# A change to a kernel

A Trainium2 kernel in Tile for eight cores. Each change is traced through the code before it is run; then its result is given, and at the end why.

## The inputs

From the reference program:

~~~python
D_MODEL = 1024
BATCH = 1
SEQ = 512
DEPTH = 2
N_A = DEPTH // 2
N_B = DEPTH - N_A
POOL_WINDOWS = (2, 4, 8, 16)
POOL_GROUPS = len(POOL_WINDOWS)
GC = D_MODEL // POOL_GROUPS
N_HEADS = 16
HEAD_DIM = D_MODEL // N_HEADS
D_FF = 4 * D_MODEL
Q_BLOCK = 128
EPS = 1e-6
kernel_name = "yoco_pool_stickbreak_trunk"
_drawn_inputs = setup_float32
def setup_float32(seed: int = 0) -> dict:
    key = jax.random.key(0)
    ks = jax.random.split(key, 16)
    D, HD = D_MODEL, N_HEADS * HEAD_DIM
    nrm = lambda k, shape, fan_in: jax.random.normal(k, shape, jnp.float32) * (fan_in ** -0.5)
    gain = lambda k, shape: 1.0 + 0.05 * jax.random.normal(k, shape, jnp.float32)
    return {
        "x": jax.random.normal(ks[0], (BATCH, SEQ, D), jnp.float32),
        "pool_w": nrm(ks[1], (N_A, POOL_GROUPS, GC, GC), GC),
        "pool_scale": 0.5 + jax.random.uniform(ks[2], (N_A, D), jnp.float32),
        "w_q": nrm(ks[3], (N_B, D, HD), D),
        "w_kv": nrm(ks[4], (D, 2 * HD), D),
        "kv_norm_g": gain(ks[5], (D,)),
        "w_o": nrm(ks[6], (N_B, HD, D), HD),
        "w_up": nrm(ks[7], (DEPTH, D, D_FF), D),
        "w_down": nrm(ks[8], (DEPTH, D_FF, D), D_FF),
        "mix_pre_g": gain(ks[9], (DEPTH, D)),
        "mix_post_g": gain(ks[10], (DEPTH, D)),
        "mlp_pre_g": gain(ks[11], (DEPTH, D)),
        "mlp_post_g": gain(ks[12], (DEPTH, D)),
    }
def setup_float32(seed=0):
    import zlib
    import numpy as np
    out = dict(_drawn_inputs(seed))
    spreads = {}
    factors = {}
    for name, (base, spread) in spreads.items():
        noise = np.random.default_rng([zlib.crc32(name.encode()), seed]).standard_normal(out[name].shape)
        drawn = base * np.exp(spread * noise) if base else spread * noise
        out[name] = __import__('jax').numpy.asarray(drawn.astype(out[name].dtype))
    for name, factor in factors.items():
        out[name] = (out[name] * factor).astype(out[name].dtype)
    return out
def setup_inputs():
    return {k: jnp.asarray(v).astype(jnp.bfloat16) for k, v in setup_float32(0).items()}
~~~

## The kernel

This version passes the check below.

~~~python
import ml_dtypes
import numpy as np
import concourse.bass as bass
from concourse import mybir
from concourse.expressions_rust import smax
BF = mybir.dt.bfloat16
F32 = mybir.dt.float32
ACTF = mybir.ActivationFunctionType
ALU = mybir.AluOpType
AX = ("core_a", "core_b", "hbm")
D, S, TC, NC = 1024, 512, 16, 4
EPS = 1e-6
NEG = -1e30
WINDOWS = (2, 4, 8, 16)
def input_shard_spec():
    return {
        "w_q": (None, None, AX),
        "w_o": (None, AX, None),
        "w_up": (None, None, AX),
        "w_down": (None, AX, None),
    }
def _band_table():
    tab = np.zeros((8, 128, 5, 64), np.float32)
    for r in range(8):
        for c in range(NC):
            start = max(16 * r - 16, 0) if c == 0 else 128 * c + 16 * r - 16
            for i in range(TC):
                t = 128 * c + 16 * r + i
                col = c * 16 + i
                for g, w in enumerate(WINDOWS):
                    n = min(t + 1, w)
                    for s in range(t - n + 1, t + 1):
                        tab[r, c * 32 + s - start, g, col] += 1.0 / n
                    tab[r, c * 32 + t - start, g, col] -= 1.0
                tab[r, c * 32 + t - start, 4, col] = 1.0
    return tab.reshape(8, 128, 320).astype(ml_dtypes.bfloat16)
def _const_table():
    c = np.zeros((128, 5, 128), np.float32)
    k = np.arange(128)[:, None]
    m = np.arange(128)[None, :]
    c[:, 0] = k == m
    c[:, 1] = 1.0
    c[:, 2] = -1.0 * (k > m)
    c[:, 3] = -1.0
    c[:, 4] = np.where(k < m, 0.0, NEG)
    return c.reshape(128, 640).astype(ml_dtypes.bfloat16)
class Buf:
    def __init__(self, pool, shape, dtype, name, bufs=None):
        self.pool, self.shape, self.dtype, self.name, self.bufs = pool, shape, dtype, name, bufs
        self.tile, self.acc, self.users = None, [], []
        self.psum = name in ("mm", "z", "r", "o", "sm")
    @property
    def t(self):
        if self.tile is None:
            self.tile = self.pool.tile(self.shape, self.dtype, name=self.name, tag=self.name, bufs=self.bufs)
        return self.tile
class Op:
    def __init__(self, alts, g, rel, late, bias, lat):
        self.alts, self.g, self.rel, self.late, self.bias = alts, g, rel, late, bias
        self.lat = LAT[alts[0][0]] if lat is None else lat
        self.deps, self.bufs, self.succ = set(), [], []
        self.start = self.end = self.ins = None
LAT = {"PE": 0.2, "ACT": 0.14, "DVE": 0.14, "POOL": 0.15, "DMA": 0.3}
PRIO_TABLE = {
    'attn': {0: 262.12, 1: 245.47, 2: 163.06, 3: 108.19},
    'b1': {0: 319.92, 1: 330.75, 2: 396.75, 3: -208.66},
    'b1n': {0: 42.22, 1: 262.99, 2: 481.58, 3: 194.81},
    'b2': {0: 511.55, 1: 93.47, 2: 189.86, 3: 155.47},
    'dn0': {0: 127.38, 1: 77.16, 2: 36.48, 3: -79.14},
    'dn1': {0: -204.91, 1: -118.32, 2: -140.28, 3: 391.07},
    'dn2': {0: 172.22, 1: -88.77, 2: 79.67, 3: 3.08},
    'fin': {0: -85.89, 1: -183.91, 2: -23.16, 3: 226.93},
    'foldkv_norm_g0128': {0: -328.04},
    'foldmix_pre_g1128': {0: -55.11},
    'foldmlp_pre_g0512': {0: -50.18},
    'foldmlp_pre_g1512': {0: -112.38},
    'load': {0: -429.31, 1: -135.58},
    'n0': {0: -32.47, 1: -49.03, 2: -410.31, 3: -650.87},
    'pre': {0: -148.61, 1: -73.36, 2: -144.77, 3: -226.64},
    'qkv': {0: -185.91, 1: -86.66, 2: -215.15, 3: 137.90},
    'up0': {0: -111.20, 1: 297.41, 2: 63.38, 3: 63.99},
    'up1': {0: 137.01, 1: 618.85, 2: 67.84, 3: 59.15},
}
PRIO = {(st, c): v for st, row in PRIO_TABLE.items() for c, v in row.items()}
JOINT = ((("fin", 0), ("fin", 1)),)
class Sched:
    def __init__(self):
        self.ops, self.c, self.stage = [], 0, "n0"
    def at(self, stage, c):
        self.stage, self.c = stage, c
    def op(self, alts, r=(), w=(), rel=0.0, late=0.0, bias=0.0, lat=None):
        o = Op(alts, (self.stage, self.c), rel, late, bias, lat)
        for wr, lst in ((False, r), (True, w)):
            for k in lst:
                b, sub = k if isinstance(k, tuple) else (k, None)
                for s2, o2, w2 in b.acc:
                    both_pe = alts[0][0] == o2.alts[0][0] == "PE"
                    if o2 is not o and ((wr or w2) and (sub is None or s2 is None or sub == s2) or (b.psum and not both_pe)):
                        o.deps.add(o2)
                b.acc.append((sub, o, wr))
                if b not in o.bufs:
                    o.bufs.append(b)
                    b.users.append(o)
        self.ops.append(o)
        return o
    def prepare(self):
        for i, o in enumerate(self.ops):
            o.i = i
            for d in o.deps:
                d.succ.append(o)
            o.ring = [b for b in o.bufs if b.bufs]
        for o in reversed(self.ops):
            o.cp = min(a[1] for a in o.alts) + max((o.lat + s.late + s.cp for s in o.succ), default=0.0)
    def run(self, prio):
        for o in self.ops:
            o.end, o.left, o.t0 = None, len(o.deps), o.rel
            o.p = o.cp + o.bias + prio.get(o.g, 4.0 * (NC - 1 - o.g[1]) + (8.0 if o.g == ("n0", 0) else 0.0))
            for b in o.ring:
                b.live = False
        free = {e: 0.0 for e in LAT}
        rings = {}
        order = []
        ready = [o for o in self.ops if o.left == 0]
        while ready:
            best = None
            for o in ready:
                t0, ok = o.t0, True
                for b in o.ring:
                    if not b.live:
                        ring = rings.setdefault((id(b.pool), b.name), [])
                        if len(ring) >= b.bufs:
                            for u in ring[-b.bufs].users:
                                if u.end is None:
                                    ok = False
                                    break
                                if u.end + u.lat > t0:
                                    t0 = u.end + u.lat
                            if not ok:
                                break
                if not ok:
                    continue
                for eng, dur, fn in o.alts:
                    st = max(t0, free[eng])
                    key = (int(st * 10), -o.p, st + dur, o.i)
                    if best is None or key < best[0]:
                        best = (key, o, eng, st, dur, fn)
            assert best is not None, "no op can run"
            _, o, eng, st, dur, fn = best
            o.eng, o.start, o.end, o.fn = eng, st, st + dur, fn
            free[eng] = o.end
            for b in o.ring:
                if not b.live:
                    b.live = True
                    rings.setdefault((id(b.pool), b.name), []).append(b)
            ready.remove(o)
            order.append(o)
            for s in o.succ:
                s.left -= 1
                same = eng == "PE" and s.alts[0][0] == "PE"
                s.t0 = max(s.t0, o.end + (0.0 if same else o.lat) + s.late)
                if s.left == 0:
                    ready.append(s)
        assert len(order) == len(self.ops)
        order.sort(key=lambda o: o.start)
        self.makespan = max(o.end for o in order)
        return order
def _group_table():
    t = np.arange(64) // 4
    return (t[:, None] == t[None, :]).astype(np.float32)
def kernel(tc, ins, outs):
    nc = tc.nc
    PE, DVE, ACT, POOL, SP = nc.tensor, nc.vector, nc.scalar, nc.gpsimd, nc.sync
    out = outs[0]
    band_d = nc.inline_tensor(_band_table(), name="bandtab")
    const_d = nc.inline_tensor(_const_table(), name="consttab")
    group_d = nc.inline_tensor(_group_table(), name="grouptab")
    with (
        tc.sbuf_pool(name="const", bufs=1) as cp,
        tc.sbuf_pool(name="work", bufs=2) as wp,
        tc.psum_pool(name="pmm", bufs=3) as pmm,
        tc.psum_pool(name="pz", bufs=2) as pz,
        tc.psum_pool(name="pr", bufs=1) as pr,
        tc.psum_pool(name="po", bufs=1) as po,
        tc.psum_pool(name="psm", bufs=1) as psm,
    ):
        S = Sched()
        op = S.op
        def const(shape, dtype, name):
            return Buf(cp, shape, dtype, name)
        def work(shape, dtype, name, bufs=4):
            return Buf(wp, shape, dtype, name, 1 if name.endswith("48") else bufs)
        def pe(n, cols, fn, **k):
            return op([("PE", n * max(0.027, cols * 0.000515), fn)], **k)
        def act(n, fn, psum=False, **k):
            return op([("ACT", (0.05 if psum else 0.09) + n / 1200, fn)], **k)
        def dve(n, fn, rate=1, **k):
            return op([("DVE", 0.07 + n / 960 / rate, fn)], **k)
        def copy(n, out_, in_, **k):
            return op([
                ("ACT", 0.05 + n / 1200, lambda: ACT.copy(out_(), in_())),
                ("DVE", 0.07 + n / 960, lambda: DVE.tensor_copy(out_(), in_())),
            ], **k)
        pid = SP.partition_id()
        xh = const([128, D], BF, "xh")
        tab = const([128, 5, 64], BF, "tab")
        rb = const([128, 5, 64], BF, "rb")
        cst = const([128, 5, 128], BF, "cst")
        graw = const([80, 128], BF, "graw")
        poolw = const([128, 4, 2, 256], BF, "poolw")
        x2d = ins["x"][0]
        SP.dma_start(out=xh.t[32:96, :], in_=x2d[bass.ds(pid * 16 + 112, 256), :].rearrange("(c r) d -> c r d", r=128)[:, 0:32, :])
        SP.dma_start(out=xh.t[96:128, :], in_=x2d[bass.ds(pid * 16 + 368, 32), :])
        SP.dma_start(out=xh.t[0:32, :], in_=x2d[bass.ds(smax(pid * 16 - 16, 0), 32), :])
        SP.dma_start(out=tab.t[:], in_=band_d[bass.ds(pid, 1), :, :].rearrange("o k (g t) -> (o k) g t", g=5))
        row = 0
        gidx = {}
        POOL.dma_start(out=cst.t[:, 0:1, :], in_=const_d[:, 0:128].rearrange("p (a b) -> p a b", a=1))
        for i, (nm, n) in enumerate((("mix_pre_g", 2), ("pool_scale", 1), ("mix_post_g", 2), ("mlp_pre_g", 2), ("mlp_post_g", 2), ("kv_norm_g", 1))):
            src = ins[nm][:, :] if nm != "kv_norm_g" else ins[nm][:].unsqueeze(0)
            (ACT if i in (0, 1, 5) else POOL).dma_start(out=graw.t[row:row + 8 * n, :], in_=src.rearrange("l (k p) -> (l k) p", p=128))
            for l in range(n):
                gidx[nm, l] = row // 8 + l
            row += 8 * n
        ACT.preload_act_table_set("natural_log_exp_and_others")
        for g in range(4):
            SP.dma_start(out=poolw.t[:, g, :, :], in_=ins["pool_w"][0, g].rearrange("(k p) d -> p k d", p=128))
        for b, tm in ((xh, 4.55), (tab, 5.0), (graw, 5.3)):
            op([("DMA", 0.0, None)], w=[b], rel=tm - 0.3)
        op([("DMA", 0.0, None)], w=[(cst, 0)], rel=4.0)
        for g in range(4):
            op([("DMA", 0.0, None)], w=[(poolw, 2 * g), (poolw, 2 * g + 1)], rel=5.25 + 0.4 * g)
        wup = [const([128, 8, 512], BF, f"wup{l}") for l in range(2)]
        wdn = [const([128, 4, 1024], BF, f"wdn{l}") for l in range(2)]
        wq = const([128, 8, 128], BF, "wq")
        wk = const([128, 8, 128], BF, "wk")
        wv = const([128, 8, 128], BF, "wv")
        wo = const([128, 1024], BF, "wo")
        grp = const([64, 64], F32, "grp")
        gtok = const([64, 256], BF, "gtok")
        last_pe = []
        def gated(mk, t, early):
            def go():
                on = None
                if not early:
                    for o in last_pe:
                        if o.end <= S.now - 1.3:
                            on = o
                    x = S.exch
                    if x is not None:
                        src = max((d for d in x.deps if d.ins is not None), key=lambda d: d.end, default=None)
                        if src is not None and (on is None or src.end > on.end):
                            on = src
                d = mk()
                if on is not None:
                    tc.add_manual_dep(d.ins, on.ins.ins.name, mybir.DependencyInfo(mybir.DependencyClass.Sync, mybir.DependencyReason.DATA), reason="weights follow exchanges")
            return go
        def load(b, sub, mk, t, dur, early=False):
            op([("DMA", dur, gated(mk, t, early))], w=[b] if sub is None else [(b, k) for k in sub], rel=t, bias=0.0 if early else -10.0, lat=0.9)
        def up_src(l, i):
            return ins["w_up"][l].rearrange("(k p) f -> p k f", p=128)[:, 2 * i:2 * i + 2, :]
        def dn_src(l, i):
            return ins["w_down"][l].rearrange("(k p) f -> p k f", p=128)[:, i:i + 1, :]
        kvv = ins["w_kv"][:, :].rearrange("(k p) f -> p k f", p=128)
        def ld_up(l, t, early=False):
            for i in range(4):
                load(wup[l], (2 * i, 2 * i + 1), lambda i=i: SP.dma_start(out=wup[l].t[:, 2 * i:2 * i + 2, :], in_=up_src(l, i)), t, 0.79, early)
        def ld_dn(l, t, early=()):
            for i in range(4):
                load(wdn[l], (i,), lambda i=i: SP.dma_start(out=wdn[l].t[:, i:i + 1, :], in_=dn_src(l, i)), t if i in early or not early else 11.0, 0.79, i in early)
        ident, ntri, nones, mneg = (cst.t[:, i, :] for i in (0, 2, 3, 4))
        ones = cp.tile([128, 128], BF, name="ones")[:]
        zeros = cp.tile([128, 128], BF, name="zeros")[:]
        epst = cp.tile([128, 1], F32, name="epst")
        kz = [const([128, 2, 128], BF, f"kz{c}") for c in range(NC)]
        vz = [const([128, 384], BF, f"vz{c}") for c in range(NC)]
        qs = [const([128, 128], BF, f"qs{c}") for c in range(NC)]
        DVE.memset(zeros, 0.0)
        DVE.memset(epst[:], EPS)
        DVE.memset(ones, 1.0)
        ocol = cp.tile([128, 1], BF, name="ocol")[:]
        DVE.memset(ocol, 1.0 / 128)
        for c in range(NC):
            DVE.memset(kz[c].t[:], 0.0)
            DVE.memset(vz[c].t[:], 0.0)
        def hall(n):
            return [const([128, 8, 8, TC], BF, f"{n}{c}") for c in range(NC)]
        ag_dst = [hall(f"agd{s}_") for s in range(3)]
        rs_src = [hall(f"rss{s}_") for s in range(2)]
        rs_src.append(rs_src[0])
        rs_dst = [hall(f"rsd{s}_") for s in range(3)]
        rg = [const([128, 8, TC], BF, f"rg{c}") for c in range(NC)]
        fin = [const([64, 8, 256], BF, f"fin{c}") for c in range(NC)]
        fo = [const([64, 256], BF, f"fo{c}") for c in range(NC)]
        xt = [const([64, 256], BF, f"xt{c}") for c in range(NC)]
        shared = [b.t[:] for grp in (*ag_dst, *rs_dst) for b in grp] + [b.t[:] for b in fin + rg]
        gT = const([128, 10, 8], F32, "gT")
        def gcol(nm, l, dt):
            return gT.t[:, gidx[nm, l], dt:dt + 1]
        def gain(nm, l, n):
            return gT.t[:, gidx[nm, l], :].unsqueeze(2).broadcast_to([128, 8, n])
        joint, outs_ = {}, []
        def exchange(dst, sub, dst_ap, src, src_ap, kb, srcs=None, **pat):
            key = next((k for k in JOINT if (S.stage, S.c) in k), None)
            if key:
                joint.setdefault(key, [0, None, 0, []])[0] += 1
            def go():
                j = joint[key] if key else [1, None, 0, []]
                if j[1] is None:
                    j[1] = next(S.sems)
                j[2] += S.cc.remote_dma_broadcast_einops(dst_ap(), src_ap(), remote_sem=j[1], **pat)
                j[3].append(dst_ap())
                if len(j[3]) == j[0]:
                    S.cc.wait_inc(j[1], j[2], acquire=j[3])
            e = op([("DMA", kb / 351.0, go)], r=srcs or ([src] if sub is None else [(src, sub)]), w=[(dst, sub)], late=0.5)
            e.is_exch = True
        def fold8(sq, n):
            part = work([128, n], BF, f"part{n}", 2)
            def red():
                with nc.allow_low_precision("partial sums of squares"):
                    return DVE.tensor_reduce(part.t[:], sq.t[:].rearrange("p d t -> p t d"), mybir.AxisListType.X, ALU.add)
            dve(8 * n, red, r=[sq], w=[part])
            return part
        def sumsq(sq, n, lhs=None, E=None, pre=True):
            part = fold8(sq, n) if pre else None
            sps = Buf(psm, [128, n], F32, "sm", 1)
            def go():
                if E is not None:
                    PE.matmul(sps.t[:], lhsT=ones, rhs=E[0].t[:, E[1]], start=True, stop=False)
                if pre:
                    return PE.matmul(sps.t[:], lhsT=ones, rhs=part.t[:], start=E is None, stop=True)
                for dt in range(8):
                    m = PE.matmul(sps.t[:], lhsT=ones if lhs is None else lhs.t[:, dt, :], rhs=sq.t[:, dt, :], start=dt == 0 and E is None, stop=dt == 7)
                return m
            pe((1 if pre else 8) + (E is not None), n, go, r=[part if pre else sq] + ([lhs] if lhs else []) + ([E[0]] if E else []), w=[sps])
            return sps
        def rsq(src, n, direct=False, dt=F32):
            ln, r = work([128, n], F32, f"ln{n}"), work([128, n], dt, f"rr{n}" if dt == F32 else "rb")
            if direct:
                act(n, lambda: ACT.activation(ln.t[:], src.t[:], ACTF.Ln, scale=1.0 / D), r=[src], w=[ln])
            else:
                act(n, lambda: ACT.activation(ln.t[:], src.t[:], ACTF.Ln, bias=epst[:], scale=1.0 / D), r=[src], w=[ln])
            act(n, lambda: ACT.activation(r.t[:], ln.t[:], ACTF.Exp, scale=-0.5), r=[ln], w=[r])
            return r
        def bc(r, n):
            return r.t[:].unsqueeze(1).broadcast_to([128, 8, n])
        def square(m, mk, n, **k):
            sq = work([128, 8, n], BF, f"sq{n}")
            act(8 * n, lambda: ACT.activation(sq.t[:], m(), ACTF.Square), True, r=[mk], w=[sq], **k)
            return sq
        def post(m, mk, g, gk, n, E=None, lhs=None, rel=0.0):
            q, t = work([128, 8, n], F32, f"q{n}"), work([128, 8, n], F32, f"t{n}")
            sq = square(m, mk, n, rel=rel)
            dve(8 * n, lambda: DVE.tensor_tensor(q.t[:], m(), g(), ALU.mult), r=[mk, gk], w=[q], rel=rel + 1.1)
            r = rsq(sumsq(sq, n, lhs, E, lhs is None), n, E is not None)
            for k, c in enumerate(cuts(n)):
                dve(8 * (c.stop - c.start), lambda c=c: DVE.tensor_tensor(t.t[:, :, c], q.t[:, :, c], bc(r, n)[:, :, c], ALU.mult), r=[q, r], w=[(t, k)], bias=-3.0 * k)
            return t
        def cuts(n):
            return [slice(0, 16), slice(16, n)] if n > 16 else [slice(0, n)]
        def epsterm(h, n, k=1):
            sq, v, E = work([128, 8, n], BF, f"sqe{n}"), work([128, n], F32, f"ve{n}"), work([128, k * n], BF, f"E{k}_{n}", 4)
            act(8 * n, lambda: ACT.activation(sq.t[:], h.t[:], ACTF.Square), r=[h], w=[sq])
            sps = sumsq(sq, n)
            dve(n, lambda: DVE.tensor_scalar(v.t[:], sps.t[:], 1.0 / D, EPS, ALU.mult, ALU.add), r=[sps], w=[v])
            vb = (lambda: v.t[:].unsqueeze(2).broadcast_to([128, n, k]))
            dve(k * n, lambda: DVE.scalar_tensor_tensor(E.t[:].rearrange("p (n k) -> p n k", k=k), vb(), EPS * D / 128, vb(), ALU.mult, ALU.mult), r=[v], w=[E])
            return E
        def addres(xb, xs, t, n, send):
            h, x1 = work([128, 8, n], BF, f"h{n}"), work([128, 8, n], F32, f"x1_{n}", 9 if n == TC else 1)
            for k, c in enumerate(cuts(n)):
                dve(8 * (c.stop - c.start), lambda c=c: DVE.tensor_tensor(h.t[:, :, c], xb.t[:, :, xs][:, :, c], t.t[:, :, c], ALU.add), r=[xb, (t, k)], w=[(h, k)], bias=-3.0 * k)
            send(h)
            dve(8 * n, lambda: DVE.tensor_tensor(x1.t[:], xb.t[:, :, xs], t.t[:], ALU.add), r=[xb, t], w=[x1])
            return x1, epsterm(h, n)
        X = [None] * NC
        E = [None] * NC
        full = slice(0, TC)
        def up(l, c, nb):
            S.at(f"up{l}", c)
            hb = ag_dst[2 * l][c]
            u, ur = work([128, 4, 128], BF, "u"), work([128, 4, 128], BF, "ur")
            per = 4 // nb
            for b in range(nb):
                ps = Buf(pmm, [128, per, 128], F32, "mm", 3)
                halves = [(0, range(4)), (1, range(4, 8))] if l == 1 or c == 0 else [(None, range(8))]
                for half, kts in halves:
                    for i in range(per):
                        def go(m=per * b + i, i=i, ps=ps, kts=kts):
                            for kt in kts:
                                mm = PE.matmul(ps.t[:, i, :], lhsT=wup[l].t[:, kt, m * 128:m * 128 + 128], rhs=hb.t[:, :, kt, :], start=kt == 0 and (i == 0 or len(kts) == 8), stop=kt == 7, skip_group_check=len(kts) < 8)
                            return mm
                        pe(len(kts), 128, go, r=[(hb, half)] + [(wup[l], k) for k in kts], w=[(ps, i)])
                sl = slice(per * b, per * b + per)
                act(128 * per, lambda sl=sl, ps=ps: ACT.activation(ur.t[:, sl, :], ps.t[:], ACTF.Relu), True, r=[ps], w=[(ur, b)])
                dve(128 * per, lambda sl=sl: DVE.tensor_tensor(u.t[:, sl, :], ur.t[:, sl, :], ur.t[:, sl, :], ALU.mult), 2, r=[(ur, b)], w=[(u, k) for k in range(per * b, per * b + per)])
            return u
        def down(st, c, wb, w, ub, u, nk, sizes=(4, 4), groups=None):
            S.at(f"dn{st}", c)
            src, dst = rs_src[st][c], rs_dst[st][c]
            groups = groups or [list(range(nk))]
            slot = (lambda k: 2 * (k % 4) + k // 4) if st == 2 else (lambda k: k)
            def view(base, n):
                if st < 2:
                    return src.t[:, :, base:base + n, :].rearrange("p s d t -> p d s t")
                tj = src.t[:].rearrange("p s d t -> p s (d t)").rearrange("p s (i t j) -> p s i t j", i=2, j=4)
                return tj[:, :, base // 4, :, base % 4:base % 4 + n].rearrange("p s t d -> p d s t")
            banks, base = [], 0
            for n in sizes:
                banks.append((base, n, Buf(pmm, [128, n, 128], F32, "mm", 3)))
                base += n
            for gi, kts in enumerate(groups):
                for base, n, ps in banks:
                    step = 2 if nk > 1 else 4
                    for h in range(0, n, step):
                        def go(base=base, ps=ps, h=h, kts=kts, step=step, n=n):
                            for m in range(h, min(h + step, n)):
                                for kt in kts:
                                    first = (m == 0 and kt == 0) if len(groups) > 1 else kt == 0
                                    mm = PE.matmul(ps.t[:, m, :], lhsT=w(kt, slot(base + m) * 128), rhs=u(kt), start=first, stop=kt == nk - 1, skip_group_check=len(groups) > 1)
                            return mm
                        pe(min(step, n - h) * len(kts), 128, go, r=[(ub, k) for k in kts] + [wb], w=[(ps, h)])
            for bi, (base, n, ps) in enumerate(banks):
                copy(128 * n,
                     lambda base=base, n=n: view(base, n),
                     lambda ps=ps: ps.t[:].rearrange("p d (s t) -> p d s t", s=8),
                     r=[ps], w=[(src, base)])
                if base + n in (4, 8):
                    dp = (base + n) // 4 - 1
                    sl = slice(4 * dp, 4 * dp + 4)
                    exchange(dst, dp, lambda sl=sl: dst.t[:, :, sl, :], src, lambda sl=sl: src.t[:, :, sl, :], 128, srcs=[(src, b) for b, _, _ in banks if b // 4 == dp], rearrange="R p S d t -> S p R d t")
        def mlp(l, c):
            last = l == 1 and c == NC - 1
            u = up(l, c, 2 if last else 1)
            down(2 * l, c, wdn[l], lambda kt, o: wdn[l].t[:, kt, o:o + 128], u, lambda kt: u.t[:, kt, :], 4,
                 sizes=(4, 2, 2) if last else (4, 4), groups=[[0, 1], [2, 3]] if last else None)
        def tree(st, c, i, levels):
            src, n = rs_dst[st][c], 8
            sl = slice(4 * i, 4 * i + 4)
            for _ in range(levels):
                n //= 2
                if (st, c, n) not in trees:
                    trees[st, c, n] = work([128, n, 8, TC], BF, f"pa{n}", 2)
                dst = trees[st, c, n]
                dve(64 * n, lambda src=src, dst=dst, n=n: DVE.tensor_tensor(dst.t[:, :, sl, :], src.t[:, 0:n, sl, :], src.t[:, n:2 * n, sl, :], ALU.add), 2, r=[(src, i)], w=[(dst, i)])
                src = dst
            return src, n
        trees = {}
        def reduce(st, c):
            red = work([128, 8, TC], F32, "red", 2)
            for i in range(2):
                sl = slice(4 * i, 4 * i + 4)
                src, n = tree(st, c, i, 2)
                dve(64, lambda sl=sl, src=src: DVE.tensor_tensor(red.t[:, sl, :], src.t[:, 0, sl, :], src.t[:, 1, sl, :], ALU.add), r=[(src, i)], w=[(red, i)])
            return red
        def b1(c):
            S.at("b1", c)
            red = reduce(0, c)
            xb, xs = X[c]
            t = post(lambda: red.t[:], red, lambda: gain("mlp_post_g", 0, TC), gT, TC, E[c])
            h, x1 = work([128, 8, TC], BF, f"h{TC}"), work([128, 8, TC], F32, f"x1_{TC}", 9)
            dve(128, lambda: DVE.tensor_tensor(h.t[:], xb.t[:, :, xs], t.t[:], ALU.add), r=[xb, t], w=[h])
            gather(ag_dst[1][c], h, True)
            dve(128, lambda: DVE.tensor_tensor(x1.t[:], xb.t[:, :, xs], t.t[:], ALU.add), r=[xb, t], w=[x1])
            X[c] = (x1, full)
            S.at("b1n", c)
            sq = work([128, 8, TC], BF, f"sqe{TC}")
            act(128, lambda: ACT.activation(sq.t[:], x1.t[:], ACTF.Square), r=[x1], w=[sq])
            r = rsq(sumsq(sq, TC), TC, dt=BF)
            exchange(rg[c], None, lambda: rg[c].t[:], r, lambda: r.t[:], 32, repeat="R p t -> S p R t")
        def gather(dst, h, kr=False):
            for k in range(2):
                ks = slice(4 * k, 4 * k + 4)
                exchange(dst, k, lambda ks=ks: dst.t[:, ks, :, :] if kr else dst.t[:, :, ks, :], h, lambda ks=ks: h.t[:, ks, :], 128, srcs=[h], repeat="R p k t -> S p k R t" if kr else "R p k t -> S p R k t")
        def b2(c):
            S.at("b2", c)
            red = reduce(1, c)
            t = post(lambda: red.t[:], red, lambda: gain("mix_post_g", 1, TC), gT, TC)
            xb, xs = X[c]
            h, xp = work([128, 8, TC], BF, f"h{TC}"), work([128, 2, TC, 4], BF, "xp")
            dve(128, lambda: DVE.tensor_tensor(h.t[:], xb.t[:, :, xs], t.t[:], ALU.add), r=[xb, t], w=[h])
            gather(ag_dst[2][c], h)
            S.at("pre", c)
            perm = (lambda a: a.rearrange("p (j i) t -> p i t j", i=2))
            dve(128, lambda: DVE.tensor_tensor(xp.t[:], perm(xb.t[:, :, xs]), perm(t.t[:]), ALU.add), r=[xb, t], w=[xp])
            E[c] = epsterm(h, TC, 4)
            tp = Buf(pmm, [64, 2, 128], BF, "mm", 3)
            def go():
                for i in range(2):
                    mm = PE.transpose(tp.t[:, i, :], xp.t[:, i, :, :].rearrange("p t j -> p (t j)"), ident)
                return mm
            pe(3.6, 128, go, r=[xp, (cst, 0)], w=[tp])
            copy(256, lambda: xt[c].t[:], lambda: tp.t[:].rearrange("p i f -> p (i f)"), r=[tp], w=[xt[c]])
        def qkv(c):
            S.at("qkv", c)
            hb = ag_dst[1][c]
            ps, pv, rv = Buf(pmm, [128, 2, 128], F32, "mm", 3), Buf(pmm, [128, 128], F32, "mm", 3), Buf(psm, [128, 1], F32, "sm", 1)
            rc = work([128, 1], F32, "rc")
            for half in range(2):
                kts = range(4 * half, 4 * half + 4)
                for i, w in enumerate((wk, wq)):
                    def go(i=i, w=w, kts=kts):
                        for kt in kts:
                            mm = PE.matmul(ps.t[:, i, :], lhsT=w.t[:, kt, :], rhs=hb.t[:, kt, :, :], start=kt == 0 and i == 0, stop=kt == 7, skip_group_check=True)
                        return mm
                    pe(4, 128, go, r=[(hb, half)] + [(w, k) for k in kts], w=[(ps, i)])
                def gv(kts=kts):
                    for kt in kts:
                        mm = PE.matmul(pv.t[:], lhsT=hb.t[:, kt, :, :], rhs=wv.t[:, kt, :], start=kt == 0, stop=kt == 7)
                    return mm
                pe(4, 128, gv, r=[(hb, half)] + [(wv, k) for k in kts], w=[pv])
            rr = rg[c].t[:].rearrange("p r t -> p (r t)")
            pe(6, 1, lambda: PE.matmul(rv.t[:], lhsT=rr, rhs=ocol, start=True, stop=True), r=[rg[c]], w=[rv])
            dve(1, lambda: DVE.tensor_copy(rc.t[:], rv.t[:]), r=[rv], w=[rc])
            def ekq():
                DVE.tensor_tensor(kz[c].t[0:64, 0, :], ps.t[0:64, 0, :], rr[0:64], ALU.mult)
                DVE.tensor_tensor(kz[c].t[64:128, 1, :], ps.t[64:128, 0, :], rr[64:128], ALU.mult)
                return DVE.scalar_tensor_tensor(qs[c].t[:], ps.t[:, 1, :], 0.125, rr, ALU.mult, ALU.mult)
            op([("DVE", 0.6, ekq)], r=[ps, rg[c]], w=[kz[c], qs[c]])
            vo = (lambda: vz[c].t[:].rearrange("p (h x) -> p h x", x=192)[:, :, 0:64])
            vi = (lambda: pv.t[:].rearrange("p (h x) -> p h x", x=64))
            op([("DVE", 0.2, lambda: DVE.tensor_scalar(vo(), vi(), rc.t[:], None, ALU.mult)),
                ("ACT", 0.17, lambda: ACT.activation(vo(), vi(), ACTF.Copy, scale=rc.t[:]))], r=[pv, rc], w=[vz[c]])
        def attn(c):
            S.at("attn", c)
            sps = {}
            ob = Buf(po, [128, 128], F32, "o", 1)
            for top in range(c, -1, -2):
                js = [j for j in (top, top - 1) if j >= 0]
                nb = len(js)
                w = 256 * nb
                zt = Buf(pz, [128, 2, 2, 128], F32, "z", 2)
                tz, e, sp, a = work([128, 2, 2, 128], F32, "tz", 3), work([128, 2, 2, 128], F32, "e", 3), work([128, 2, 2, 128], BF, "sp", 6), work([128, 2, 2, 128], BF, "a", 3)
                def gz(js=js, zt=zt):
                    first = True
                    for b, j in enumerate(js):
                        for h in range(2):
                            mm = PE.matmul(zt.t[:, b, h, :], lhsT=kz[j].t[:, h, :], rhs=qs[c].t[:], start=first, stop=False, skip_group_check=True)
                            first = False
                        if j == c:
                            mm = PE.matmul(zt.t[:, b, :, :], lhsT=ident, rhs=mneg.unsqueeze(1).broadcast_to([128, 2, 128]), start=False, stop=False, skip_group_check=True)
                    return mm
                pe(1, w + (256 if top == c else 0), gz, r=[kz[j] for j in js] + [qs[c], cst], w=[zt])
                dve(w, lambda zt=zt, tz=tz, nb=nb: DVE.tensor_scalar(tz.t[:, 0:nb], zt.t[:, 0:nb], 30.0, None, ALU.min), r=[zt], w=[tz])
                act(w, lambda tz=tz, e=e, nb=nb: ACT.activation(e.t[:, 0:nb], tz.t[:, 0:nb], ACTF.Exp), r=[tz], w=[e])
                act(w, lambda e=e, nb=nb: ACT.activation(e.t[:, 0:nb], e.t[:, 0:nb], ACTF.Ln, bias=1.0), w=[e])
                dve(w, lambda zt=zt, e=e, sp=sp, nb=nb: DVE.tensor_tensor(sp.t[:, 0:nb], zt.t[:, 0:nb], e.t[:, 0:nb], ALU.max), r=[zt, e], w=[sp])
                dve(w, lambda zt=zt, e=e, tz=tz, nb=nb: DVE.tensor_tensor(zt.t[:, 0:nb], tz.t[:, 0:nb], e.t[:, 0:nb], ALU.subtract), r=[e, tz], w=[zt])
                for b, j in enumerate(js):
                    sps[j] = (sp, b)
                def gt(js=js, zt=zt, nb=nb):
                    for b, j in enumerate(js):
                        for jj in range(c, j, -1):
                            s, sb = sps[jj]
                            PE.matmul(zt.t[:, b, :, :], lhsT=nones, rhs=s.t[:, sb, :, :], start=False, stop=False, skip_group_check=True)
                        s, sb = sps[j]
                        mm = PE.matmul(zt.t[:, b, :, :], lhsT=ntri, rhs=s.t[:, sb, :, :], start=False, stop=b == nb - 1, skip_group_check=True)
                    return mm
                nmm = sum(c - j + 1 for j in js)
                pe(nmm, 256, gt, r=[sps[jj][0] for jj in range(js[-1], c + 1)] + [cst], w=[zt])
                act(w, lambda zt=zt, a=a, nb=nb: ACT.activation(a.t[:, 0:nb], zt.t[:, 0:nb], ACTF.Exp), True, r=[zt], w=[a])
                def ga(js=js, a=a):
                    for b, j in enumerate(js):
                        for h in range(2):
                            mm = PE.matmul(ob.t[:], lhsT=vz[j].t[:, 128 * h:128 * h + 128], rhs=a.t[:, b, h, :], start=j == c and h == 0, stop=j == 0 and h == 1, skip_group_check=True)
                    return mm
                pe(2 * nb, 128, ga, r=[a] + [vz[j] for j in js], w=[ob])
            o = work([128, 128], BF, "ob")
            copy(128, lambda: o.t[:], lambda: ob.t[:], r=[ob], w=[o])
            down(1, c, wo, lambda kt, f: wo.t[:, f:f + 128], o, lambda kt: o.t[:], 1)
        def final(c):
            S.at("fin", c)
            tail = c == NC - 1
            red = Buf(pmm, [64, 2, 128], F32, "mm", 3)
            for i in range(2):
                sb, nr = tree(2, c, i, 0 if tail else 3)
                def go(i=i, sb=sb, nr=nr):
                    for R in range(nr):
                        mm = PE.matmul(red.t[:, i, :], lhsT=sb.t[:, R, 4 * i:4 * i + 4, :].rearrange("p j t -> p (j t)"), rhs=ident, start=R == 0, stop=R == nr - 1)
                    return mm
                pe(nr + 1.6, 128, go, r=[(sb, i), (cst, 0)], w=[(red, i)])
            sqj, ss, q = work([64, 2, 128], BF, "sqj", 2), work([64, 1], F32, "ssj", 2), work([64, 2, 128], F32, "qj", 2)
            act(300, lambda: ACT.activation(sqj.t[:], red.t[:], ACTF.Square, accum_out=ss.t[:]), True, r=[red], w=[sqj, ss])
            dve(256, lambda: DVE.tensor_tensor(q.t[:], red.t[:], gtok.t[:].rearrange("p (i f) -> p i f", i=2), ALU.mult), r=[red, gtok], w=[q])
            sps = Buf(psm, [64, 1], F32, "sm", 1)
            eb = E[c]
            def gs():
                PE.matmul(sps.t[:], lhsT=eb.t[:], rhs=ones[:, 0:1], start=True, stop=False)
                return PE.matmul(sps.t[:], lhsT=grp.t[:], rhs=ss.t[:], start=False, stop=True)
            pe(10, 1, gs, r=[ss, grp, eb], w=[sps])
            ln, r = work([64, 1], F32, "lnt"), work([64, 1], F32, "rrt")
            act(1, lambda: ACT.activation(ln.t[:], sps.t[:], ACTF.Ln, scale=1.0 / D), r=[sps], w=[ln])
            act(1, lambda: ACT.activation(r.t[:], ln.t[:], ACTF.Exp, scale=-0.5), r=[ln], w=[r])
            dve(256, lambda: DVE.scalar_tensor_tensor(fo[c].t[:], q.t[:].rearrange("p i f -> p (i f)"), r.t[:], xt[c].t[:], ALU.mult, ALU.add), r=[q, r, xt[c]], w=[fo[c]])
            n = 2 if tail else 1
            for k in range(n):
                ps_, ts = slice(64 // n * k, 64 // n * (k + 1)), slice(TC // n * k, TC // n * (k + 1))
                exchange(fin[c], k, lambda ps_=ps_: fin[c].t[ps_, :, :], fo[c], lambda ps_=ps_: fo[c].t[ps_, :], 256 // n, srcs=[fo[c]], repeat="R p f -> S p R f")
                def wr(ps_=ps_, ts=ts):
                    o = out[0, c * 128:c * 128 + 128, :].rearrange("(r t) d -> r t d", r=8)[:, ts, :]
                    SP.dma_start(out=o.rearrange("r t (j x) -> (t j) r x", j=4), in_=fin[c].t[ps_, :, :])
                def late_wr(wr=wr):
                    outs_.append(wr)
                    j = next((joint[k] for k in JOINT if ("fin", c) in k), None)
                    if j is None or len(j[3]) == j[0]:
                        while outs_:
                            w = outs_.pop(0)
                            w()
                op([("DMA", 0.73 / n, late_wr)], r=[(fin[c], k)], late=1.2)
        gps = Buf(po, [128, 128], F32, "o", 1)
        pe(1, 80, lambda: PE.matmul(gps.t[:, 0:80], lhsT=graw.t[:], rhs=cst.t[0:80, 0, 0:80], start=True, stop=True), r=[graw, (cst, 0)], w=[gps])
        dve(80, lambda: DVE.tensor_copy(gT.t[:].rearrange("p a b -> p (a b)"), gps.t[:, 0:80]), r=[gps], w=[gT])
        sqd, sqd2 = (wk.t[:, 4 * i:4 * i + 4, :].rearrange("p a b -> p (a b)") for i in range(2))
        ss, st, r0 = const([128, 2], F32, "ss"), const([128, 1], F32, "st"), const([128, 1], F32, "r0")
        sb0 = const([128, 1], F32, "sb0")
        act(700, lambda: ACT.activation(sqd, xh.t[:, 0:512], ACTF.Square, accum_out=ss.t[:, 0:1]), r=[xh], w=[(wk, 0), (ss, 0)])
        dve(512, lambda: DVE.scalar_tensor_tensor(sqd2, xh.t[:, 512:1024], 1.0, xh.t[:, 512:1024], ALU.mult, ALU.mult, accum_out=ss.t[:, 1:2]), r=[xh], w=[(wk, 4), (ss, 1)])
        dve(1, lambda: DVE.tensor_scalar(sb0.t[:], ss.t[:, 1:2], 1.0 / D, EPS, ALU.mult, ALU.add), r=[(ss, 1)], w=[sb0])
        act(100, lambda: ACT.activation(st.t[:], ss.t[:, 0:1], ACTF.Ln, bias=sb0.t[:], scale=1.0 / D), r=[sb0, (ss, 0)], w=[st])
        act(1, lambda: ACT.activation(r0.t[:], st.t[:], ACTF.Exp, scale=-0.5), r=[st], w=[r0])
        dve(64, lambda: DVE.tensor_copy(rb.t[:, 4, :], tab.t[:, 4, :]), r=[tab], w=[(rb, 1)])
        dve(256, lambda: DVE.tensor_scalar(rb.t[:, 0:4, :], tab.t[:, 0:4, :], r0.t[:], None, ALU.mult), 2, r=[tab, r0], w=[(rb, 0)])
        y = [const([128, 8, n], BF, f"y{n}") for n in (16, 48)]
        xr = [const([128, 8, n], F32, f"xr{n}") for n in (16, 48)]
        def mix(yp, dts, ts, n):
            for j, dt in enumerate(dts):
                g = dt // 2
                mm = PE.matmul(yp.t[:, j, :], lhsT=xh.t[:, dt * 128:dt * 128 + 128], rhs=rb.t[:, g::4 - g, ts], start=True, stop=True)
            return mm
        yp0 = Buf(pmm, [128, 8, 32], F32, "mm", 3)
        pe(8, 32, lambda: mix(yp0, range(8), slice(0, 16), 16), r=[xh, rb], w=[yp0])
        copy(128, lambda: y[0].t[:], lambda: yp0.t[:, :, 0:16], r=[yp0], w=[y[0]])
        copy(128, lambda: xr[0].t[:], lambda: yp0.t[:, :, 16:32], r=[yp0], w=[xr[0]], bias=-3.0)
        S.at("n0", 1)
        for b in range(2):
            yp = Buf(pz, [128, 4, 96], F32, "z", 2)
            pe(4, 96, lambda b=b, yp=yp: mix(yp, range(4 * b, 4 * b + 4), slice(16, 64), 48), r=[xh, rb], w=[yp])
            copy(192, lambda b=b: y[1].t[:, 4 * b:4 * b + 4, :], lambda yp=yp: yp.t[:, :, 0:48], r=[yp], w=[(y[1], b)], bias=-2.0)
            copy(192, lambda b=b: xr[1].t[:, 4 * b:4 * b + 4, :], lambda yp=yp: yp.t[:, :, 48:96], r=[yp], w=[(xr[1], b)], bias=-6.0, rel=9.2)
        S.at("n0", 0)
        pgm, ps2, psl = const([128, 8], F32, "pgm"), const([128, 8], F32, "ps2"), const([128, 8, 128], BF, "psl")
        dve(8, lambda: DVE.tensor_tensor(pgm.t[:], gT.t[:, gidx["pool_scale", 0], :], gT.t[:, gidx["mix_post_g", 0], :], ALU.mult), r=[gT], w=[pgm])
        dve(8, lambda: DVE.tensor_tensor(ps2.t[:], gT.t[:, gidx["pool_scale", 0], :], gT.t[:, gidx["pool_scale", 0], :], ALU.mult), r=[gT], w=[ps2])
        for dt in range(8):
            w = (lambda dt=dt: poolw.t[:, dt // 2, dt % 2, :])
            op([("DVE", 0.2, lambda dt=dt, w=w: DVE.tensor_scalar(w(), w(), gcol("mix_pre_g", 0, dt), None, ALU.mult)),
                ("ACT", 0.4, lambda dt=dt, w=w: ACT.activation(w(), w(), ACTF.Copy, scale=gcol("mix_pre_g", 0, dt)))], r=[gT], w=[(poolw, dt)])
        for dt in range(8):
            op([("DVE", 0.16, lambda dt=dt: DVE.tensor_scalar(psl.t[:, dt, :], ones, ps2.t[:, dt:dt + 1], None, ALU.mult)),
                ("ACT", 0.3, lambda dt=dt: ACT.activation(psl.t[:, dt, :], ones, ACTF.Copy, scale=ps2.t[:, dt:dt + 1])),
                ("POOL", 0.57, lambda dt=dt: POOL.tensor_scalar(psl.t[:, dt, :], ones, ps2.t[:, dt:dt + 1], None, ALU.mult))], r=[ps2], w=[(psl, dt)], bias=-3.0)
        def fold(w, n, nm, l, bias):
            S.at(f"fold{nm}{l}{n}", 0)
            for kt in range(8):
                eng = [("DVE", 0.27 if n == 512 else 0.165, lambda kt=kt: DVE.tensor_scalar(w.t[:, kt, :], w.t[:, kt, :], gcol(nm, l, kt), None, ALU.mult))]
                if bias == 0.0 and kt == 1:
                    eng = [("POOL", 1.54, lambda kt=kt: POOL.tensor_scalar(w.t[:, kt, :], w.t[:, kt, :], gcol(nm, l, kt), None, ALU.mult))]
                elif bias < 0.0 or kt == 7:
                    eng.append(("ACT", 0.62 if n == 512 else 0.3, lambda kt=kt: ACT.activation(w.t[:, kt, :], w.t[:, kt, :], ACTF.Copy, scale=gcol(nm, l, kt))))
                op(eng, r=[gT], w=[(w, kt)], bias=bias, late=0.0 if bias == 0.0 else 0.4, rel=10.7 if bias == 0.0 and kt == 7 else 0.0)
        mps = []
        for yi, n in enumerate((16, 48)):
            S.at("n0", yi)
            mp = Buf(pmm, [128, 8, n], F32, "mm", 3)
            for hh in range(2):
                def go(hh=hh, mp=mp, yi=yi):
                    for dt in range(4 * hh, 4 * hh + 4):
                        g, m = dt // 2, dt % 2
                        for k in range(2):
                            mm = PE.matmul(mp.t[:, dt, :], lhsT=poolw.t[:, g, k, m * 128:m * 128 + 128], rhs=y[yi].t[:, 2 * g + k, :], start=k == 0, stop=k == 1)
                    return mm
                pe(8, n, go, r=[(poolw, 4 * hh + i) for i in range(4)] + [y[0] if yi == 0 else (y[1], hh)], w=[(mp, hh)])
            mps.append(mp)
        def n0(lo, hi):
            n = 16 * (hi - lo)
            sl = slice(0, n)
            S.at("n0", lo)
            mp = mps[min(lo, 1)]
            t = post(lambda: mp.t[:], mp, lambda: pgm.t[:].unsqueeze(2).broadcast_to([128, 8, n]), pgm, n, lhs=psl, rel=9.3 if lo else 0.0)
            def send(h):
                for c in range(lo, hi):
                    S.c = c
                    i = 16 * (c - lo)
                    for k in range(2 if c == 0 else 1):
                        ks = slice(4 * k, 4 * k + 4) if c == 0 else slice(0, 8)
                        exchange(ag_dst[0][c], k if c == 0 else None, lambda c=c, ks=ks: ag_dst[0][c].t[:, :, ks, :], h, lambda i=i, ks=ks: h.t[:, ks, i:i + 16], 128 if c == 0 else 256, srcs=[(h, 1 if c > 1 else 0)], repeat="R p k t -> S p R k t")
                S.c = lo
            x1, e = addres(xr[min(lo, 1)], sl, t, n, send)
            for c in range(lo, hi):
                i = 16 * (c - lo)
                X[c], E[c] = (x1, slice(i, i + 16)), (e, slice(i, i + 16))
        S.at("n0", 0)
        junk = Buf(pr, [128, 128], F32, "r", 1)
        warms = []
        def warm(n, k, dur, t, step):
            def go():
                for _ in range(k):
                    m = PE.matmul(junk.t[:], lhsT=zeros, rhs=zeros, start=True, stop=True)
                return m
            for i in range(n):
                o = op([("PE", dur * k, go)], w=[junk], rel=t + step * i, bias=-200.0)
                o.deps = set(warms[-1:])
                warms.append(o)
        warm(11, 5, 0.107, 0.5, 0.535)
        warm(36, 2, 0.066, 6.5, 0.17)
        warm(96, 1, 0.066, 30.0, 0.35)
        ld_up(0, 5.85, True)
        S.at("load", 1)
        ld_dn(0, 5.9, (0, 1))
        fold(wup[0], 512, "mlp_pre_g", 0, 0.0)
        n0(0, 1)
        n0(1, 4)
        S.at("load", 0)
        T1 = 16.5
        load(cst, (1,), lambda: SP.dma_start(out=cst.t[:, 2:5, :], in_=const_d[:, 256:640].rearrange("p (a b) -> p a b", a=3)), T1, 0.3)
        qv = ins["w_q"][0].rearrange("(k p) f -> p k f", p=128)
        for w, src in ((wk, lambda k: kvv[:, k, bass.ds(pid * 128, 128)]), (wq, lambda k: qv[:, k, :]), (wv, lambda k: kvv[:, k, bass.ds(pid * 128 + 1024, 128)])):
            for i in range(2):
                load(w, range(4 * i, 4 * i + 4), lambda w=w, src=src, i=i: SP.dma_start(out=w.t[:, 4 * i:4 * i + 4, :], in_=src(slice(4 * i, 4 * i + 4))), T1, 0.75)
        load(wo, None, lambda: SP.dma_start(out=wo.t[:], in_=ins["w_o"][0]), T1, 0.79)
        load(grp, None, lambda: SP.dma_start(out=grp.t[:], in_=group_d[:, :]), T1, 0.06)
        g_src = ins["mlp_post_g"][1].rearrange("(j x) -> j x", j=4)
        load(gtok, None, lambda: SP.dma_start(out=gtok.t[:], in_=g_src.unsqueeze(0).broadcast_to([TC, 4, 256])), T1, 0.06)
        ld_up(1, T1)
        ld_dn(1, T1)
        fold(wk, 128, "kv_norm_g", 0, -25.0)
        fold(wq, 128, "mix_pre_g", 1, -25.0)
        fold(wv, 128, "kv_norm_g", 0, -25.0)
        fold(wup[1], 512, "mlp_pre_g", 1, -25.0)
        for c in range(NC):
            mlp(0, c)
        for c in range(NC):
            b1(c)
            qkv(c)
        for c in range(NC):
            attn(c)
            b2(c)
        for c in range(NC):
            mlp(1, c)
            final(c)
        S.prepare()
        nsem = sum(getattr(o, "is_exch", False) for o in S.ops) - sum(j[0] - 1 for j in joint.values())
        order = S.run(PRIO)
        E_ = mybir.EngineType
        with tc.collective(replica_groups=[list(range(8))], shared_outs=shared, sems=nsem) as cc:
            S.cc, S.sems, S.exch = cc, iter(cc.sems), None
            with tc.manual_schedule(engines={E_.PE, E_.Activation, E_.DVE, E_.Pool, E_.SP}):
                for o in order:
                    S.now = o.start
                    o.ins = o.fn() if o.fn else None
                    if o.eng == "PE":
                        last_pe.append(o)
                    if getattr(o, "is_exch", False):
                        S.exch = o
~~~

## The check

Each version is built for the chip and then run in the instruction-level simulator with its race detector on. The run must end, and the outputs must be finite and agree with the reference within bounds. A version can fail by a data race, a semaphore race, a deadlock, NaN or inf, wrong values, a read of memory that it has not written, or a refusal by the build. The simulator fills memory that was never written with NaN and refuses most reads of bytes that still belong to an earlier tile. Tile gives a tile its slot at its first write; tiles of one tag take their slots in the order in which the code first writes them, while other ready work may be reordered; a deadlock over slots is found when the kernel is built.

## Change 1, to the kernel above

~~~diff
--- before.py
+++ after.py
@@ -82,7 +82,7 @@
     'up1': {0: 137.01, 1: 618.85, 2: 67.84, 3: 59.15},
 }
 PRIO = {(st, c): v for st, row in PRIO_TABLE.items() for c, v in row.items()}
-JOINT = ((("fin", 0), ("fin", 1)),)
+JOINT = ((("b1", 0),), (("b1", 3),), (("b2", 2),), (("n0", 2), ("n0", 3)), (("b1", 1),), (("dn2", 0),), (("dn0", 0),), (("dn2", 1),))
 class Sched:
     def __init__(self):
         self.ops, self.c, self.stage = [], 0, "n0"
~~~

### Trace

1. The single hunk replaces `JOINT`.
- `(fin 0, fin 1)` is dropped.
- Single-key groups for `b1` 0, 1, 3, `b2` 2, `dn0` 0 and `dn2` 0, 1 are added.
- A pair `n0` 2 with `n0` 3 is added.
- The buffers touched are `agd0_2`, `agd0_3`, `agd1_0/1/3`, `agd2_2`, `rsd0_0`, `rsd2_0`, `rsd2_1` and `fin0/1`. Semaphores are regrouped; no pool, shape or bank changes.

2. Do the keys parse? `(("b1", 0),)` is a one-element tuple, and `(S.stage, S.c) in k` compares pairs. At `b1`, `gather` makes two exchanges before `S.at("b1n", c)`, so the count is 2 and the `rg` exchange stays outside. `down` makes dp 0 and dp 1, count 2. In `send`, `S.c = c` is set before each exchange, so the `n0` pair counts 1 + 1. Every group has two members.

3. Semaphore count. Exchanges: n0 5, dn0 8, b1 8, b1n 4, dn1 8, b2 8, dn2 8, fin 5, total 54. Before, 54 − 1 = 53; now 54 − 8 = 46. `next(S.sems)` is drawn once per group (8) and once per ungrouped exchange (54 − 16 = 38), so 46 draws meet 46 semaphores.

4. Can a partial count satisfy a wait? `j[2] +=` sums both sends, and one `wait_inc(j[1], j[2], acquire=j[3])` follows the second. Only the full sum releases it, whichever half lands first. No intermediate threshold exists on a shared semaphore; the Trainium skill's page on DMA warns against exactly such thresholds. This closes.

5. Does `final` still write? For `fin` 0, `next(..., None)` now gives None, so `late_wr` drains `outs_` at once. Its read `r=[(fin[c], k)]` places it after its own exchange, which now issues its own wait. This closes.

6. The real danger: the first exchange of a group issues no acquire. Could a reader of half 0 be emitted before the second exchange? `run` knows nothing of groups; a reader becomes ready at the first exchange's end + 0.3 + 0.5.

7. `b1` and `b2`: both halves depend on the same `h`, each 128/351 = 0.365. The first starts at s, the second can start at s + 0.365, and readers at s + 1.165. A load of at most 0.79 taking the DMA slot first would move the second to s + 1.155, still earlier. The priorities (`b1` 319.92, 330.75, −208.66; `b2` 2 189.86) stand beside loads at −429.31 − 10 plus path. Only other higher-ranked ops on the DMA slot could push further.

8. `n0` 2 and 3: both depend on `(h, 1)`, 0.73 each. `n0` 3 has −650.87, below the loads, but those are released at `T1 = 16.5`. A rough timeline puts `h` near 12 and the two exchanges near 13.6 and 14.3. `up0` 2 also needs PE, which holds `up0` 0 and 1, about 2.1 each. The second send very probably precedes.

9. `dn0` 0: the halves differ in source. Bank 1 needs 16 more matmuls, 16 × 0.0659 = 1.055, so the second exchange starts near s + 1.055 against a half-0 `tree` at s + 1.165 or later. The margin is 0.11. `dn0` 0 at 127.38 outranks `dn0` 1 and `up0` 2 and 3, while `up0` 1 (297.41) should run before it.

10. `dn2` 0 (172.22) outranks most work, but `up1` 1 (618.85) can preempt it. `dn2` 1 is −88.77, below `up1` 2 and 3, so PE may interpose between its banks. Its reader, `fin` 1, has −183.91 and needs DVE, which delays it too. If the `tree` were emitted first, it would read `rsd2_1` unacquired: a race. Settling that needs the whole schedule run, which the page does not decide.

11. Could a group deadlock? The second send of each group depends on local copies or `h`, never on data received by the first; all cores emit the same order. No cycle arises.

12. Weighing: counts, semaphores and output writes close. The riskiest access is `tree(2, 1, 0, 3)` reading `rsd2_1` half 0; only emission order protects it, through `order.sort(key=lambda o: o.start)`. No printed line proves that order wrong, and the modelled delay of 0.8 after a send favours it. The forecast is a narrow pass, with a data race on a `dn2` half as the main alternative.

Verdict before the run: it passes the check (chance of passing: 52 in 100).

### Result

The version failed with a data race.

~~~text
concourse.bass_interp.WorkerRaceCondition: Worker process crashed during simulation: 1 (exit code 1), 2 (exit code 1), 3 (exit code 1), 5 (exit code 1), 6 (exit code 1), 7 (exit code 1), 8 (exit code 1)
Worker 1 raised bass_rust.RaceCondition: Multi-core race on rsd2_1_183: prior op issued by core 0, current op issued by core 0 (detected on core 0)
READ(rsd2_1_183) without proper synchronization with prior op WRITE(rsd2_1_183) that updates collective_32_88 to 2, but this READ only waited on collective_32_88 >= 0.
Prior Instruction I-1747 :  PL RemoteDMABroadcastHostgenTriggerAnt wait:S[Activation_88]>=118 out=[dt.bfloat16@rsd2_1_183_set:[[1024, 128], [128, 8], [1, 64]]] in=[dt.bfloat16@rss0_1_660_set:[[1024, 128], [128, 8], [1, 64]]] contiguous_bytes=128 remote_sem=133 remote_sem_name=collective_32_88 local_sem_update=SyncUpdate(sync_type='semaphore', id=147, ant_name='DMAHOSTGEN0_88', update_mode='sem-add-imm', update_value=16, update_reg=None) src_stride_d=256 src_stride_i=262144 src_stride_j=0 dst_stride_s=256 dst_stride_i=262144 dst_stride_j=0 dim_i=128 dim_j=1 dst_shared=False cce=0 cce_dtype=0 re [cut]
Current Instruction I-1763 : DVE TensorTensor wait:S[DMAHOSTGEN0_88]>=176 out=[dt.bfloat16@pa4_1762_set:[[512, 128], [128, 4], [1, 64]]] in=[dt.bfloat16@rsd2_1_183_set:[[1024, 128], [128, 4], [1, 64]], dt.bfloat16@rsd2_1_183_set+512:[[1024, 128], [128, 4], [1, 64]]] op=AluOpType.add  update:S[DVE_88]++1 layer=timed_kernel
Prior Instruction Traceback:
File "kernel.py", line 749, in kernel
o.ins = o.fn() if o.fn else None
File "kernel.py", line 310, in go
j[2] += S.cc.remote_dma_broadcast_einops(dst_ap(), src_ap(), remote_sem=j[1], **pat)
~~~

## Trying a fix

Steps 6, 10 and 12 found it. I-1763 is the DVE `tree` add reading half 0 of `rsd2_1_183`; it waits for `collective_32_88` >= 0 because it precedes the group's `wait_inc`. Readers need both sends as dependencies. Binding every group also covers the `dn0`, `dn2` 0 and `n0` groups.

~~~diff
--- before.py
+++ after.py
@@ -299,5 +299,5 @@
         def gain(nm, l, n):
             return gT.t[:, gidx[nm, l], :].unsqueeze(2).broadcast_to([128, 8, n])
-        joint, outs_ = {}, []
+        joint, outs_, members = {}, [], {}
         def exchange(dst, sub, dst_ap, src, src_ap, kb, srcs=None, **pat):
             key = next((k for k in JOINT if (S.stage, S.c) in k), None)
@@ -314,4 +314,6 @@
             e = op([("DMA", kb / 351.0, go)], r=srcs or ([src] if sub is None else [(src, sub)]), w=[(dst, sub)], late=0.5)
             e.is_exch = True
+            if key:
+                members.setdefault(key, set()).add(e)
         def fold8(sq, n):
             part = work([128, n], BF, f"part{n}", 2)
@@ -738,4 +740,8 @@
             mlp(1, c)
             final(c)
+        for grouped in members.values():
+            for o in S.ops:
+                if o not in grouped and o.deps & grouped:
+                    o.deps |= grouped
         S.prepare()
         nsem = sum(getattr(o, "is_exch", False) for o in S.ops) - sum(j[0] - 1 for j in joint.values())
~~~

Every op that touches a grouped buffer now starts after all of its group's sends, so `order.sort` places it after `wait_inc`. In all eight groups the readers are created after both sends, so `cp` stays computable and no cycle forms. The 46 semaphores are unchanged. The new dependencies shift the schedule, which could expose a slot deadlock in a work or PSUM ring; waiting before taking a tile makes that unlikely. Chance of passing: 85 in 100.

The patched version passed the check.

The run confirms that the added dependencies end the race with all eight groups kept; it was not run on a chip. The patch cures the fault: readers of a first half are emitted after the last send, so the overlap with the second send is given up. Edges through a shared source, as from `dn0` 0 to the `dn2` 0 copies, are likely more order than needed. The forecast's "Every op that touches a grouped buffer" is too wide: the loop binds only ops that already depend on one of the group's sends, and the ops that fill the sources still run before them. No run tested the other groups' edges alone.

## Why change 1 failed

Here `wait_inc` executes nothing; it makes later accesses of its `acquire=` buffers, not earlier ones, wait for the count (settled fact). In `go` it runs under `if len(j[3]) == j[0]`, so in a group every reader has to be emitted after the last send. Before the change each `dn2` half had its own semaphore and its own `wait_inc`, declared in the exchange on which its readers depend.

On a chip the failing version does harm: the add waits for no arrival and may sum slices that have not landed (not run).

The trace in hindsight. Step 6 went wrong: "end + 0.3 + 0.5". It charged the exchange's `late=0.5` to its reader. The code is `s.t0 = max(s.t0, o.end + (0.0 if same else o.lat) + s.late)`, where `s` is the successor and a `tree` has `late` 0. Readers open at s + 0.665, not s + 1.165.

Step 7's "still earlier" at s + 1.155 therefore fails, and step 9's "margin is 0.11" becomes −0.39. Step 8's "released at `T1 = 16.5`" misses slices 2 and 3 of `wdn[0]`, which `ld_dn(0, 5.9, (0, 1))` releases at 11.0. Whether any group other than `dn2` 1 would have raced is not shown: the patched version orders their readers outright.

Step 10 named the right buffer and race, but took `fin` 1's −183.91 as a delay. The key begins `int(st * 10)`, so priority breaks ties only within a tenth; an idle DVE takes the reader. Step 12 leaned on the false 0.8.

The counts in step 3 (54, 53, 46) are right. Step 11's lack of a cycle is not contradicted.

To carry over. When two sends share one deferred `wait_inc`, check for every reader of the first half that it is emitted after that `wait_inc`: either a dependency on the last send ensures it, or code that holds the reader back until the group is complete, as `late_wr` does, or the order has to be worked out with the scheduler's own formula, including whose `late` it adds.
